# A change to a kernel

A Trainium2 kernel in Tile. Each change is traced through the code before it is run; then its result is given, and at the end why.

## The inputs

From the reference program:

~~~python
D_MODEL = 1024
BATCH = 1
SEQ = 2048
DEPTH = 1
CHUNK = 64
D_MIX = D_MODEL
D_A = D_MIX // 2
D_B = D_MIX - D_A
A_HEADS = 4
A_BLOCK = 128
A_HEAD_DIM = D_A // A_HEADS
B_HEADS = 4
B_DK = D_B // 2
B_DV = D_B
B_HEAD_K = B_DK // B_HEADS
B_HEAD_V = B_DV // B_HEADS
B_GATE_RANK = 16
B_GATE_TAU = 16.0
D_FF = 4 * D_MODEL
D_IN = 2 * D_A + 2 * B_DK + 2 * B_DV + B_GATE_RANK
EPS = 1e-6
kernel_name = "hybrid_gmlp_gla_sqrelu_sandwich"
_drawn_inputs = setup_inputs
def setup_inputs(seed: int = 0) -> dict:
    key = jax.random.key(seed)
    ks = jax.random.split(key, 20)
    n = jax.random.normal
    def gain(k, d):
        return 1.0 + 0.05 * n(k, (DEPTH, d), jnp.float32)
    return {
        "x": n(ks[0], (BATCH, SEQ, D_MODEL), jnp.float32),
        "pre_mix_g": gain(ks[1], D_MODEL),
        "w_in": n(ks[2], (DEPTH, D_MODEL, D_IN), jnp.float32) * D_MODEL ** -0.5,
        "gmlp_ln_g": gain(ks[3], D_A),
        "gmlp_ln_b": 0.02 * n(ks[4], (DEPTH, D_A), jnp.float32),
        "gmlp_ws": n(ks[5], (DEPTH, A_HEADS, A_BLOCK, A_BLOCK), jnp.float32) * A_BLOCK ** -0.5,
        "gmlp_bs": 1.0 + 0.1 * n(ks[6], (DEPTH, A_HEADS, A_BLOCK), jnp.float32),
        "gmlp_out_g": gain(ks[7], D_A),
        "gla_gate_w": n(ks[8], (DEPTH, B_GATE_RANK, B_DK), jnp.float32) * B_GATE_RANK ** -0.5,
        "gla_gate_b": 0.5 * n(ks[9], (DEPTH, B_DK), jnp.float32),
        "gla_out_g": gain(ks[10], B_DV),
        "w_out": n(ks[11], (DEPTH, D_MIX, D_MODEL), jnp.float32) * D_MIX ** -0.5,
        "post_mix_g": gain(ks[12], D_MODEL),
        "pre_ff_g": gain(ks[13], D_MODEL),
        "w_ff1": n(ks[14], (DEPTH, D_MODEL, D_FF), jnp.float32) * D_MODEL ** -0.5,
        "w_ff2": n(ks[15], (DEPTH, D_FF, D_MODEL), jnp.float32) * D_FF ** -0.5,
        "post_ff_g": gain(ks[16], D_MODEL),
    }
def setup_inputs(seed=0):
    import zlib
    import numpy as np
    out = dict(_drawn_inputs(seed))
    spreads = {}
    factors = {'gmlp_ln_g': 10.357,
     'gmlp_ln_b': 25.083,
     'gla_out_g': 2.869,
     'gmlp_bs': 3.854,
     'gmlp_out_g': 2.971}
    for name, (base, spread) in spreads.items():
        noise = np.random.default_rng([zlib.crc32(name.encode()), seed]).standard_normal(out[name].shape)
        drawn = base * np.exp(spread * noise) if base else spread * noise
        out[name] = __import__('jax').numpy.asarray(drawn.astype(out[name].dtype))
    for name, factor in factors.items():
        out[name] = (out[name] * factor).astype(out[name].dtype)
    return out
~~~

## The kernel

This version passes the check below. Parts that the changes do not touch are left out, as marked.

~~~python
from contextlib import ExitStack
import numpy as np
import concourse.bass as bass
import concourse.tile as tile
from concourse import mybir
from concourse._compat import with_exitstack
F32 = mybir.dt.float32
F32R = mybir.dt.float32r
U32 = mybir.dt.uint32
AF = mybir.ActivationFunctionType
ALU = mybir.AluOpType
PSUM = bass.MemoryType.PSUM
DRAM = bass.MemoryType.DRAM
P = 128
D = 1024
S = 2048
KT = D // P
DFF = 4 * D
EPS = 1e-6
TB = 512
NB = S // TB
TPB = TB // P
NT = S // P
NBIG = 36
# ... lines 25 to 36 stand in the diff
    "k": [(1280, 256)],
    "g": [(2048, 512)],
    "v": [(512, 512)],
    "u": [(0, 512)],
}
class Jobs:
    def __init__(self):
        self.queue = []
        self.active = []
        self.now = 0
    def add(self, *jobs):
        self.queue.extend(jobs)
    def step(self):
        for j, (fn, most) in enumerate(self.queue):
            if len(self.active) >= 4:
                break
            if sum(x[0] == most for x in self.active) < most:
                self.active.append([most, fn(), 0])
                self.queue.pop(j)
                break
        for x in self.active:
            if x[2] <= self.now:
                wait = next(x[1], None)
                if wait is None:
                    self.active.remove(x)
                else:
                    x[2] = self.now + wait
                return True
        return False
    def tick(self, steps=1):
        self.now += 1
        for _ in range(steps):
            self.step()
    def drain(self):
        while self.queue or self.active:
            if not self.step():
                self.now += 1
@with_exitstack
def trunk(
    ctx: ExitStack, tc, x, xt, pre_mix_g, w_in, ln_g, ln_b, wst, bst, out_g, gate_w, gate_b,
    w_out, post_mix_g, pre_ff_g, w1, w2, post_ff_g, tri, sel, mask, ident_in, out,
):
    nc = tc.nc
    v, a, pe, pool, dma = nc.vector, nc.scalar, nc.tensor, nc.gpsimd, nc.sync
    ctx.enter_context(tc.manual_schedule(engines={mybir.EngineType.PE}))
    cst = ctx.enter_context(tc.tile_pool(name="cst", bufs=1))
# ... lines 83 to 94 stand in the diff
    dma.dma_start(gpre, pre_mix_g)
    ident = cst.tile([P, P], F32, name="ident")
    outg = cst.tile([P, KT], F32, name="outg")
    fgt = cst.tile([P, KT], F32, name="fgt")
    def slot(name, dt=F32, tag="big"):
        return big.tile([P, 512], dt, name=name, tag=tag, bufs=4 if tag == "four" else NBIG)
    def split_lo(out_lo, src, hi):
        v.tensor_tensor(out_lo, src, hi.bitcast(F32), ALU.subtract)
    def mm3(ps, ahi, alo, bhi, blo, start, stop):
        pe.matmul(ps, ahi, blo, start=start, stop=False)
        pe.matmul(ps, ahi, bhi, start=False, stop=False)
        pe.matmul(ps, alo, bhi, start=False, stop=stop)
    def bank(name, tag="mx"):
        return ps.tile([P, 512], F32, name=name, tag=tag)
    def rsqrt(small, ss, n, scale, name):
        r = small.tile([P, n], F32, name=f"rs_{name}", tag="rs", bufs=6)
        v.tensor_scalar(r, ss, scale, EPS, ALU.mult, ALU.add)
        pool.tensor_tensor(r, r, mhalf[:, :n], ALU.pow)
        return r
    lng = mix.tile([P, 512], F32, name="lng")
    lnb = mix.tile([P, 512], F32, name="lnb")
    gw = mix.tile([16, 256], F32, name="gw")
    gb = mix.tile([P, 256], F32, name="gb")
    wt = mix.tile([P, 512], F32, name="wt")
    bs = mix.tile([P, 4], F32, name="bs")
    msk = mix.tile([P, P], U32, name="msk")
    trif = mix.tile([P, 260], F32, name="trif")
    trir = mix.tile([P, 260], F32R, name="trir")
    stm = [mix.tile([P, 512], F32, name=f"stm{i}") for i in range(2)]
    qtm = [mix.tile([P, 512], F32, name=f"qtm{i}") for i in range(2)]
    pg = wp.tile([P, D], F32, name="pg", tag="pg")
    def consts():
        dma.dma_start(ident, ident_in)
        dma.dma_start(gw, gate_w)
        dma.dma_start(gb, gate_b.partition_broadcast(P))
        dma.dma_start(msk, mask)
        dma.dma_start(trif[:, 0:256], tri)
        dma.dma_start(trif[:, 256:258], sel)
        dma.dma_start(lng, ln_g.partition_broadcast(P))
        dma.dma_start(lnb, ln_b.partition_broadcast(P))
        dma.dma_start(wt, wst)
        dma.dma_start(bs, bst)
        dma.dma_start(outg, out_g)
        dma.dma_start(fgt, pre_ff_g)
        dma.dma_start(pg, post_mix_g.partition_broadcast(P))
        v.tensor_copy(trir[:, 0:258], trif[:, 0:258])
        v.memset(wt.rearrange("p (h i) -> p h i", h=4)[64:P, :, 0:64], 0.0)
        for s in stm + qtm:
            v.memset(s, 0.0)
    def stage(name):
        return wp.tile([P, 512], F32, name=name, tag="ws", bufs=NS)
    loads = {}
    def load_y(b, k):
        xs = stage(f"xt_{b}_{k}")
        dma.dma_start(xs, xt[k * P:(k + 1) * P, b * TB:(b + 1) * TB])
        hi, lo = slot(f"yh_{b}_{k}", F32R), slot(f"yl_{b}_{k}", F32R)
        a.activation(hi, xs, AF.Copy, scale=gpre[:, k:k + 1])
        v.scalar_tensor_tensor(lo, xs, gpre[:, k:k + 1], hi.bitcast(F32), ALU.mult, ALU.subtract)
        return hi, lo
    def load_w(name, src, cols, k, gain=None):
        st = stage(f"ws_{name}_{k}")
        at = 0
        for c0, c in cols:
# ... lines 158 to 165 stand in the diff
            split_lo(lo, st, hi)
        else:
            a.activation(hi, st, AF.Copy, scale=gain)
            v.scalar_tensor_tensor(lo, st, gain, hi.bitcast(F32), ALU.mult, ALU.subtract)
        return hi, lo
    def product(name, ks, lhs, rhs, evac, steps=1, before=None):
        pss = None
        for k in ks:
            if before:
                before(k)
            wh, wl = rhs(k)
            lh = [lhs(k, t) for t in range(TPB)]
            if pss is None:
                pss = [bank(f"pp_{name}_{t}", "mm") for t in range(TPB)]
            for t in range(TPB):
                mm3(pss[t][:, :wh.shape[-1]], *lh[t], wh, wl, k == ks[0], k == ks[-1])
            if k == ks[-1]:
                for t in range(TPB):
                    evac(t, pss[t][:, :wh.shape[-1]])
            jobs.tick(steps)
    def stats_x(b):
        ss = mix.tile([P, 2, TPB], F32, name=f"ssx{b}", tag="ssx", bufs=2)
        for t in range(TPB):
            for hf in range(2):
                xr = stage(f"xr_{b}_{t}_{hf}")
                i = b * TPB + t
                dma.dma_start(xr, x[i * P:(i + 1) * P, hf * 512:(hf + 1) * 512])
                a.activation(xr, xr, AF.Square, accum_out=ss[:, hf, t:t + 1])
                if (t, hf) != (TPB - 1, 1):
                    yield
        s1, s2 = ss[:, 0, :], ss[:, 1, :]
        v.tensor_tensor(s1, s1, s2, ALU.add)
        r = mix.tile([P, TPB], F32, name=f"rx{b}", tag="rx", bufs=2)
        v.tensor_scalar(r, s1, 1.0 / D, EPS, ALU.mult, ALU.add)
        pool.tensor_tensor(r, r, mhalf[:, :TPB], ALU.pow)
        rx[b] = r
    jobs = Jobs()
    rx = {}
    ys = {}
    z = {}
    ab = {}
    state = None
    def put(i, src, part):
        pt = bank(f"pt{i}_{part}")
        for k in range(4):
            pe.transpose(pt[:, k * P:(k + 1) * P], src[:, k * P:(k + 1) * P], ident)
        hi, lo = slot(f"abh{i}_{part}", F32R), slot(f"abl{i}_{part}", F32R)
        a.copy(hi, pt)
        split_lo(lo, pt, hi)
        ab[i, part] = (hi, lo)
    table = None
    def lookup(out_, in_, func, **kw):
        nonlocal table
        both = func in (AF.Exp, AF.Ln)
        pre = None
        if both and table != "ln":
            pre = tc.keep_in_program_order(a.preload_act_table_set("natural_log_exp_and_others"))
        r = a.activation(out_, in_, func, **kw)
        if pre is not None:
            tc.keep_in_program_order(r)
        if func != AF.Copy:
            table = "ln" if both else func
    def gla(i):
        nonlocal state
        qlr, kk, vb, sg = z.pop(("q", i)), z.pop(("k", i)), z.pop(("vb", i)), z.pop(("g", i))
        p0 = bank(f"lt{i}")
        pe.transpose(p0[0:16, 0:P], qlr[:, 256:272], ident)
        lrt = mix.tile([16, P], F32, name=f"lrt{i}", tag="lrt", bufs=2)
        v.tensor_copy(lrt, p0[0:16, 0:P])
        yield 1
        p1 = bank(f"gt{i}")
        pe.matmul(p1[:, 0:256], lrt, gw, start=True, stop=True)
        xs = mix.tile([P, 256], F32, name=f"xs{i}", tag="xs", bufs=2)
        v.tensor_tensor(xs, p1[:, 0:256], gb, ALU.add)
        e = mix.tile([P, 256], F32, name=f"e{i}", tag="e", bufs=2)
        a.activation(e, xs, AF.Abs)
        lookup(e, e, AF.Exp, scale=-1.0)
        lookup(e, e, AF.Ln, bias=1.0)
        v.scalar_tensor_tensor(xs, xs, 0.0, e, ALU.min, ALU.subtract)
        lah = mix.tile([P, 256], F32R, name=f"lah{i}", tag="lah", bufs=2)
        lal = mix.tile([P, 256], F32R, name=f"lal{i}", tag="lal", bufs=2)
        v.tensor_copy(lah, xs)
        split_lo(lal, xs, lah)
        yield 3
        p2 = bank(f"cm{i}")
        for n, m in ((0, 0), (256, P)):
            pe.matmul(p2[:, n:n + 256], trir[:, m:m + P], lal, start=True, stop=False)
            pe.matmul(p2[:, n:n + 256], trir[:, m:m + P], lah, start=False, stop=True)
        p3 = bank(f"dc{i}")
        for hf in range(2):
            sl = slice(hf * P, (hf + 1) * P)
            pe.matmul(p3[:, 2 * hf:2 * hf + 2], lal[:, sl], trir[:, 256:258], start=True, stop=False)
            pe.matmul(p3[:, 2 * hf:2 * hf + 2], lah[:, sl], trir[:, 256:258], start=False, stop=True)
# ... lines 259 to 262 left out
        lookup(e1, p2[:, 0:256], AF.Exp)
        lookup(e2, p2[:, 0:256], AF.Exp, scale=-1.0)
        lookup(e3, p2[:, 256:512], AF.Exp)
# ... lines 266 to 269 left out
        v.scalar_tensor_tensor(qe, qlr[:, 0:256], 0.125, e1, ALU.mult, ALU.mult)
        v.tensor_tensor(ke, kk, e2, ALU.mult)
        pool.tensor_tensor(kd, kk, e3, ALU.mult)
        yield 2
        p4 = bank(f"qk{i}")
# ... lines 275 to 278 left out
        a.copy(kt, p4[:, 256:512])
# ... lines 280 to 282 left out
        a.copy(qv[0:64, :, 0, :], pv[0:64])
        v.tensor_copy(qv[64:P, :, 1, :], pv[64:P])
        yield 1
        p5 = bank(f"sc{i}")
        for hf in range(2):
            sl = slice(hf * 256, (hf + 1) * 256)
            pe.matmul(p5[:, sl], kt[:, hf * P:(hf + 1) * P], qt[:, sl], start=True, stop=True)
        sm = stm[i % 2]
        v.copy_predicated(
            sm.rearrange("p (h i) -> p h i", h=4), msk.unsqueeze(1).broadcast_to([P, 4, P]),
            p5.rearrange("p (h i) -> p h i", h=4),
        )
        before = state
        if before is not None:
            sp = mix.tile([P, 256], F32, name=f"sp{i}", tag="sp", bufs=2)
            for hf in range(2):
                v.tensor_scalar(sp[:, hf * P:(hf + 1) * P], before[:, hf * P:(hf + 1) * P],
                                dec[:, 2 * hf:2 * hf + 1], None, ALU.mult)
        if i < NT - 1:
            p7 = bank(f"up{i}")
# ... lines 303 to 306 left out
            state = mix.tile([P, 256], F32, name=f"st{i}", tag="st", bufs=2)
            for hf in range(2):
                sl = slice(hf * P, (hf + 1) * P)
                if before is None:
                    v.tensor_copy(state[:, sl], p7[:, sl])
                else:
                    v.scalar_tensor_tensor(state[:, sl], before[:, sl], dec[:, 2 * hf + 1:2 * hf + 2],
                                           p7[:, sl], ALU.mult, ALU.add)
        yield 2
        p6 = bank(f"o{i}")
        for h in range(4):
            hs, hf = slice(h * P, (h + 1) * P), h // 2
            pe.matmul(p6[:, hs], sm[:, hs], vb[:, hs], start=True, stop=before is None)
            if before is not None:
                pe.matmul(p6[:, hs], qt[:, hs], sp[:, hf * P:(hf + 1) * P], start=False, stop=True)
        ss = mix.tile([P, 4], F32, name=f"sso{i}", tag="sso", bufs=2)
        for h in range(4):
            a.activation(jk(i, h), p6[:, h * P:(h + 1) * P], AF.Square,
                         accum_out=ss[:, h:h + 1])
        r = rsqrt(mix, ss, 4, 1.0 / P, f"o{i}")
        for h in range(4):
            hs = slice(h * P, (h + 1) * P)
            v.scalar_tensor_tensor(sg[:, hs], p6[:, hs], r[:, h:h + 1], sg[:, hs], ALU.mult, ALU.mult)
        yield 2
        put(i, sg, 1)
    def jk(i, h):
        return mix.tile([P, P], F32, name=f"jo{i}_{h}", tag="jo", bufs=1)
    def spatial(i):
        vv = z["v", i]
        st = mix.tile([P, 6], F32, name=f"bn{i}", tag="bn", bufs=2)
        v.bn_stats(st, vv)
        mv = mix.tile([P, 2], F32, name=f"mv{i}", tag="mv", bufs=2)
        v.bn_aggr(mv, st)
        r = rsqrt(mix, mv[:, 1:2], 1, 1.0, f"v{i}")
        v.scalar_tensor_tensor(vv, vv, mv[:, 0:1], lng, ALU.subtract, ALU.mult)
        v.scalar_tensor_tensor(vv, vv, r, lnb, ALU.mult, ALU.add)
        yield 2
        p0 = bank(f"mixd{i}")
        for h in range(4):
            hs = slice(h * P, (h + 1) * P)
            pe.matmul(p0[:, hs], wt[:, hs], vv[:, hs], start=True, stop=True)
        v.tensor_tensor(
            vv.rearrange("p (h c) -> p h c", h=4), p0.rearrange("p (h c) -> p h c", h=4),
            bs.unsqueeze(2).broadcast_to([P, 4, P]), ALU.add,
        )
        ab[i, 3] = True
    def gate(i):
        u, vv = z.pop(("u", i)), z.pop(("v", i))
        v.tensor_tensor(u, u, vv, ALU.mult)
        ss = mix.tile([P, 1], F32, name=f"ssa{i}", tag="ssa", bufs=2)
        a.activation(vv, u, AF.Square, accum_out=ss)
        r = rsqrt(mix, ss, 1, 1.0 / 512, f"a{i}")
        v.tensor_scalar(u, u, r, None, ALU.mult)
        yield 2
        put(i, u, 0)
    def finish(b, part):
        while b >= 0 and any((i, part) not in ab for i in range(b * TPB, (b + 1) * TPB)):
            if not jobs.step():
                jobs.now += 1
    mm_out = {}
    def out_evac(b, hf):
        def go(t, pst):
            i = b * TPB + t
            if hf == 0:
                h = wp.tile([P, D], F32, name=f"h{i}", tag="h", bufs=4)
                ss = wp.tile([P, 2], F32, name=f"ssm{i}", tag="ssm", bufs=5)
                mm_out[i] = (h, ss)
            h, ss = mm_out[i]
            cs = slice(hf * 512, (hf + 1) * 512)
            a.activation(h[:, cs], pst, AF.Square, accum_out=ss[:, hf:hf + 1])
            v.tensor_tensor(h[:, cs], pst, pg[:, cs], ALU.mult)
        return go
    def hpost(i):
        b, t = i // TPB, i % TPB
        h, ss = mm_out.pop(i)
        po_, tag, n = (f, "acc", 2) if i in (NT - 4, NT - 3) else (wp, "xr", 4)
        xr = po_.tile([P, D], F32, name=f"xq{i}", tag=tag, bufs=n)
        with tc.issue_after(loads[f"{min(b + 1, NB - 1)}_k"]):
            dma.dma_start(xr, x[i * P:(i + 1) * P, :])
        v.tensor_tensor(ss[:, 0:1], ss[:, 0:1], ss[:, 1:2], ALU.add)
        r = rsqrt(wp, ss[:, 0:1], 1, 1.0 / D, f"m{i}")
        v.scalar_tensor_tensor(h, h, r, xr, ALU.mult, ALU.add)
        dma.dma_start(h_d[i], h)
        a.activation(xr, h, AF.Square, accum_out=ss[:, 1:2])
        r = rsqrt(wp, ss[:, 1:2], 1, 1.0 / D, f"h{i}")
        a.activation(xr, h, AF.Copy, scale=r)
        yield LATER if i >= NT - 2 else 3
        for hf in range(2):
            pt = bank(f"ht{i}_{hf}")
            for k in range(4):
                c = hf * 512 + k * P
                pe.transpose(pt[:, k * P:(k + 1) * P], xr[:, c:c + P], ident)
            hs = wp.tile([P, 512], F32, name=f"hts{i}_{hf}", tag="hts", bufs=2)
            v.tensor_tensor(
                hs.rearrange("p (k t) -> p k t", k=4), pt.rearrange("p (k t) -> p k t", k=4),
                fgt[:, hf * 4:hf * 4 + 4].unsqueeze(2).broadcast_to([P, 4, P]), ALU.mult,
            )
            dma.dma_start(ht_d[b][:, hf * 4:hf * 4 + 4, t * P:(t + 1) * P],
                          hs.rearrange("p (k t) -> p k t", k=4))
            if hf == 0:
                yield 1
        ab[i, 2] = True
    def row(t):
        return slice(t * P, (t + 1) * P)
    def out_proj(b, steps=2):
        def before(hf, k):
            if k == 0:
                finish(b, 0)
            if k == 3:
                finish(b - 1, 2)
        for hf in range(2):
            product(
                f"o{b}_{hf}", [4, 5, 6, 7, 0, 1, 2, 3],
                lambda k, t: tuple(z_[:, row(k % 4)] for z_ in ab[b * TPB + t, k // 4]),
                lambda k: load_w(f"o{b}_{hf}", w_out, [(hf * 512, 512)], k, outg[:, k:k + 1]),
                out_evac(b, hf), steps, lambda k: before(hf, k),
            )
    def y(b):
        def part(k, t):
            if (b, k) not in ys:
                ys[b, k] = load_y(b, k)
            return tuple(z_[:, row(t)] for z_ in ys[b, k])
        return part
    def keep(b, key, func):
        def go(t, pst):
            i = b * TPB + t
            if key in "qk":
                zt = mix.tile([P, pst.shape[-1]], F32, name=f"z{key}_{i}", tag=f"z{key}", bufs=4)
            else:
                zt = slot(f"z{key}_{i}", tag="four" if key == "g" else "big")
            if func is None:
                v.tensor_scalar(zt, pst, rx[b][:, t:t + 1], None, ALU.mult)
            else:
                lookup(zt, pst, func, scale=rx[b][:, t:t + 1])
            z[key, i] = zt
        return go
    def group(b, g, func, before=None):
        product(f"{b}_{g}", range(KT), y(b), lambda k: load_w(f"{b}_{g}", w_in, GROUPS[g], k),
                keep(b, g, func), 2, before)
    for b in range(NB):
        tiles = range(b * TPB, (b + 1) * TPB)
        if b == 0:
            stats = stats_x(0)
            def before_g(k):
                if k >= 4:
                    next(stats, None)
                    next(stats, None)
            group(b, "g", AF.Silu, before_g)
        group(b, "vb", AF.Copy)
        if b == 0:
            with tc.issue_after(loads["0_vb"]):
                consts()
        group(b, "q", None)
        group(b, "k", None)
        if b > 0:
            group(b, "g", AF.Silu, lambda k: finish(b - 1, 1) if k == KT - 1 else None)
        jobs.add(*((lambda i=i: gla(i), 2) for i in tiles))
        if b > 0:
            out_proj(b - 1)
            jobs.add(*((lambda i=i - TPB: hpost(i), 3) for i in tiles))
        group(b, "v", AF.Gelu_apprx_tanh)
        jobs.add(*((lambda i=i: spatial(i), 4) for i in tiles))
        if b < NB - 1:
            stats = stats_x(b + 1)
            def before_u(k):
                next(stats, None)
                if k > 0:
                    ys[b + 1, k - 1] = load_y(b + 1, k - 1)
            group(b, "u", AF.Gelu_apprx_tanh, before_u)
            ys[b + 1, KT - 1] = load_y(b + 1, KT - 1)
        else:
            group(b, "u", AF.Gelu_apprx_tanh)
        finish(b, 3)
        jobs.add(*((lambda i=i: gate(i), 4) for i in tiles))
# ... lines 481 to 678 stand in the diff
    mid = 64
    tri = np.zeros((P, 256), np.float32)
    tri[:, :P] = np.where((i >= mid) & (j >= mid) & (j <= i), 1 / tau, 0) - np.where(
        (i < mid) & (j > i) & (j < mid), 1 / tau, 0
    )
    tri[:, P:] = np.where(j > i, 1 / tau, 0)
    sel = np.zeros((P, 2), np.float32)
    sel[:mid, 0] = 1 / tau
    sel[:, 1] = 1 / tau
    mask = (j <= i).astype(np.uint32)
    return tri, sel, mask, np.eye(P, dtype=np.float32)
def kernel(x, pre_mix_g, w_in, gmlp_ln_g, gmlp_ln_b, gmlp_ws, gmlp_bs, gmlp_out_g, gla_gate_w, gla_gate_b,
           gla_out_g, w_out, post_mix_g, pre_ff_g, w_ff1, w_ff2, post_ff_g):
    import concourse.bacc as bacc
    from concourse.bass_utils import run_bass_kernel_spmd
    def c(z):
        return np.ascontiguousarray(z)
    x2 = c(np.asarray(x)[0])
    tri, sel, mask, ident = _constants()
    ins = {
        "x": x2,
        "xt": c(x2.T),
        "pre_mix_g": c(np.asarray(pre_mix_g)[0].reshape(KT, P).T),
        "w_in": c(np.asarray(w_in)[0]),
        "ln_g": c(np.asarray(gmlp_ln_g)[0]),
        "ln_b": c(np.asarray(gmlp_ln_b)[0]),
        "wst": c(np.asarray(gmlp_ws)[0].transpose(2, 0, 1).reshape(P, 512)),
        "bst": c(np.asarray(gmlp_bs)[0].T),
        "out_g": c(np.concatenate([np.asarray(gmlp_out_g)[0], np.asarray(gla_out_g)[0]]).reshape(KT, P).T),
        "gate_w": c(np.asarray(gla_gate_w)[0]),
        "gate_b": c(np.asarray(gla_gate_b)[0]),
        "w_out": c(np.asarray(w_out)[0]),
        "post_mix_g": c(np.asarray(post_mix_g)[0]),
        "pre_ff_g": c(np.asarray(pre_ff_g)[0].reshape(KT, P).T),
        "w1": c(np.asarray(w_ff1)[0].reshape(KT, P, DFF // P, P).transpose(2, 1, 0, 3).reshape(DFF // P, P, D)),
        "w2": c(np.asarray(w_ff2)[0]),
        "post_ff_g": c(np.asarray(post_ff_g)[0]),
        "tri": tri,
        "sel": sel,
        "mask": mask,
        "ident": ident,
    }
    nc = bacc.Bacc("TRN2", target_bir_lowering=False, num_devices=1)
    aps = [nc.dram_tensor(f"in_{n}", z.shape, mybir.dt.from_np(z.dtype), kind="ExternalInput").ap()
           for n, z in ins.items()]
    out = nc.dram_tensor("out_0", (S, D), F32, kind="ExternalOutput").ap()
    with tile.TileContext(nc) as tc:
        trunk(tc, *aps, out)
    r = run_bass_kernel_spmd(nc, [{f"in_{n}": z for n, z in ins.items()}], core_ids=[0])
    return r.results[0]["out_0"].reshape(1, S, D)
~~~

## The check

Each version is built for the chip and then run in the instruction-level simulator with its race detector on. The run must end, and the outputs must be finite and agree with the reference within bounds. A version can fail by a data race, a semaphore race, a deadlock, NaN or inf, wrong values, a read of memory that it has not written, or a refusal by the build. The simulator fills memory that was never written with NaN and refuses most reads of bytes that still belong to an earlier tile. Tile gives a tile its slot at its first write; tiles of one tag take their slots in the order in which the code first writes them, while other ready work may be reordered; a deadlock over slots is found when the kernel is built. The race detector takes semaphore waits and drains, with what follows from them, as order. Queue order serves between TensorE's matmuls and transposes, except in the row-tile case below; on another engine it does not order a compute instruction's write after an earlier compute instruction's read, whatever the distance. It also counts as data races, when nothing orders them, two engines on one PSUM bank and 32-partition quadrant, reads included; two matmuls from different row tiles of one tiling mode into one bank and quadrant; and two Pool instructions in which different Q7 cores both read or both write the same 16 partitions, the cores being counted from each operand's start partition. A wait on an engine's compute instruction covers its earlier compute instructions. Most reads of SBUF or PSUM bytes last written under another tensor's name are refused, padding included.

## Change 1, to the kernel above

~~~diff
--- before.py
+++ after.py
@@ -25,12 +25,14 @@
 NW = 6
 NS = 5
 NQ = 16
-PASSES = [(0, 640), (640, 768), (1408, 640)]
-HM = 384
-DELAY = 3
-LASTV = 1
-AT = (0, 2)
+RP = 1024
+NP = S // RP
+H = RP // 2
+NPAIR = H // P
+NC = NQ // 2
+NSP = 36
 LATER = 6
+WINO = (("a11", "b11"), ("a12", "b21"), ("s2", "t2"), ("s3", "t3"), ("a22", "t4"), ("s1", "t1"), ("s4", "b22"))
 GROUPS = {
     "vb": [(1536, 512)],
     "q": [(1024, 256), (2560, 16)],
@@ -83,12 +85,16 @@
     dram = ctx.enter_context(tc.tile_pool(name="dram", bufs=1, space=DRAM))
     ps = ctx.enter_context(tc.tile_pool(name="ps", bufs=4, space=PSUM))
     wp = ctx.enter_context(tc.tile_pool(name="wp", bufs=1, reuse_waits="tile"))
+    wqp = ctx.enter_context(ExitStack())
+    wq = wqp.enter_context(tc.tile_pool(name="wq", bufs=1, side="right", reuse_waits="tile"))
     bigp = ctx.enter_context(ExitStack())
     big = bigp.enter_context(tc.tile_pool(name="big", bufs=1, reuse_waits="tile"))
     mixp = ctx.enter_context(ExitStack())
     mix = mixp.enter_context(tc.tile_pool(name="mix", bufs=1, side="right", reuse_waits="tile"))
     h_d = [dram.tile([P, D], F32, name=f"h_d{i}") for i in range(NT)]
     ht_d = [dram.tile([P, KT, TB], F32, name=f"ht_d{b}") for b in range(NB)]
+    f_d = [[dram.tile([P, 2, D], F32, name=f"f_d{p}_{q}") for q in range(NQ)] for p in range(NP)]
+    t_d = [{key: dram.tile([P, 2, 2, 512], F32, name=f"t_d{c}_{key}") for _, key in WINO} for c in range(NC)]
     mhalf = cst.tile([P, 4], F32, name="mhalf")
     v.memset(mhalf, -0.5)
     gpre = cst.tile([P, KT], F32, name="gpre")
@@ -158,8 +164,8 @@
             last = dma.dma_start(st[:, at:at + c], src[k * P:(k + 1) * P, c0:c0 + c])
             at += c
         loads[name] = last.ins
-        hi = wp.tile([P, 512], F32R, name=f"wh_{name}_{k}", tag="wh", bufs=NW)
-        lo = wp.tile([P, 512], F32R, name=f"wl_{name}_{k}", tag="wl", bufs=NW)
+        hi = wq.tile([P, 512], F32R, name=f"wh_{name}_{k}", tag="wh", bufs=NW)
+        lo = wq.tile([P, 512], F32R, name=f"wl_{name}_{k}", tag="wl", bufs=NW)
         hi, lo, st = hi[:, :at], lo[:, :at], st[:, :at]
         if gain is None:
             a.copy(hi, st)
@@ -481,198 +487,251 @@
     out_proj(NB - 1, 4)
     mixp.close()
     bigp.close()
-    f = ctx.enter_context(tc.tile_pool(name="f", bufs=1, reuse_waits="tile"))
-    fr = ctx.enter_context(tc.tile_pool(name="fr", bufs=1, side="right", reuse_waits="tile"))
-    pfg = wp.tile([P, D], F32, name="pfg", tag="pg")
-    dma.dma_start(pfg, post_ff_g.partition_broadcast(P))
+    f1p = ctx.enter_context(ExitStack())
+    f = f1p.enter_context(tc.tile_pool(name="f", bufs=1, reuse_waits="tile"))
+    fr = f1p.enter_context(tc.tile_pool(name="fr", bufs=1, side="right", reuse_waits="tile"))
     jobs.add(*((lambda i=i: hpost(i), 4) for i in tiles))
     ht = {}
+    def plus(eng, out_, x_, y_):
+        eng.tensor_tensor(out_, x_, y_, ALU.add)
     def minus(eng, out_, x_, y_):
         eng.tensor_tensor(out_, x_, y_, ALU.subtract)
+    def right_sums(part, t1, t2):
+        def one():
+            minus(pool, t1, part["b12"], part["b11"])
+            minus(v, t2, part["b22"], t1)
+            part["t1"], part["t2"] = t1, t2
+        def three():
+            part["t3"] = part["b12"]
+            minus(pool, part["t3"], part["b22"], part["b12"])
+        def four():
+            part["t4"] = part["b21"]
+            minus(v, part["t4"], part["b21"], part["t2"])
+        return {"t2": one, "t3": three, "t4": four}
+    RIGHT = [key for _, key in WINO]
     def load_ht(p, ks):
-        t0, n = PASSES[p]
-        h = n // 2
-        part = {}
+        parts, steps = {}, {}
         for k in ks:
+            part = parts[k] = {}
             for c in range(2):
                 st = wp.tile([P, D], F32, name=f"hs{p}_{k}_{c}", tag="xr", bufs=4)
-                at = t0
-                while at < t0 + n:
-                    b, o = at // TB, at % TB
-                    m = min(TB - o, t0 + n - at)
-                    dma.dma_start(st[:, at - t0:at - t0 + m], ht_d[b][:, k + 4 * c, o:o + m])
-                    at += m
-                part[f"b{c + 1}1", k], part[f"b{c + 1}2", k] = st[:, 0:h], st[:, h:n]
-            for key in ("t1", "t2"):
-                part[key, k] = fr.tile([P, HM], F32, name=f"{key}_{p}_{k}", tag="c", bufs=5)[:, :h]
-        for key in ("b11", "t2", "b21", "t3", "t4", "t1", "b22"):
+                for n in range(2):
+                    dma.dma_start(st[:, n * H:(n + 1) * H], ht_d[2 * p + n][:, k + 4 * c, :])
+                part[f"b{c + 1}1"], part[f"b{c + 1}2"] = st[:, 0:H], st[:, H:RP]
+            steps[k] = right_sums(part, stage(f"t1_{p}_{k}"), stage(f"t2_{p}_{k}"))
+        for key in RIGHT:
             for k in ks:
-                if key == "t2":
-                    minus(pool, part["t1", k], part["b12", k], part["b11", k])
-                    minus(v, part["t2", k], part["b22", k], part["t1", k])
-                if key == "t3":
-                    part["t3", k] = part["b12", k]
-                    minus(pool, part["t3", k], part["b22", k], part["b12", k])
-                if key == "t4":
-                    part["t4", k] = part["b21", k]
-                    minus(v, part["t4", k], part["b21", k], part["t2", k])
+                if key in steps[k]:
+                    steps[k][key]()
             for k in ks:
                 po_, tag = (fr, "hta") if k < 2 else (f, "htb")
-                hi = po_.tile([P, HM], F32R, name=f"hh{p}_{k}_{key}", tag=tag, bufs=28)[:, :h]
-                lo = po_.tile([P, HM], F32R, name=f"hl{p}_{k}_{key}", tag=tag, bufs=28)[:, :h]
-                a.copy(hi, part[key, k])
-                split_lo(lo, part[key, k], hi)
+                hi = po_.tile([P, H], F32R, name=f"hh{p}_{k}_{key}", tag=tag, bufs=28)
+                lo = po_.tile([P, H], F32R, name=f"hl{p}_{k}_{key}", tag=tag, bufs=28)
+                a.copy(hi, parts[k][key])
+                split_lo(lo, parts[k][key], hi)
                 ht[p, key, k] = (hi, lo)
     lhs = {}
-    def left(name, x_, eng):
-        hi = wp.tile([P, 512], F32R, name=f"wh_{name}", tag="wh", bufs=NW)
-        lo = wp.tile([P, 512], F32R, name=f"wl_{name}", tag="wl", bufs=NW)
-        a.copy(hi, x_)
-        minus(eng, lo, x_, hi.bitcast(F32))
-        return hi, lo
     def prep(p, q):
         w = []
         for n in range(2):
             st = wp.tile([P, D], F32, name=f"w1s{p}_{q}_{n}", tag="xr", bufs=4)
             dma.dma_start(st, w1[2 * q + n])
             w += [st[:, 0:512], st[:, 512:D]]
-        a11, a12, a21, a22 = w
-        s1, s2, s3, s4 = (stage(f"s{p}_{q}_{j}") for j in range(4))
-        pool.tensor_tensor(s1, a21, a22, ALU.add)
-        minus(pool, s2, s1, a11)
-        minus(pool, s3, a11, a21)
-        minus(pool, s4, a12, s2)
-        parts = zip(("a11", "s2", "a12", "s3", "a22", "s1", "s4"), (a11, s2, a12, s3, a22, s1, s4))
-        for name, x_ in parts:
-            lhs[p, q, name] = left(f"{p}_{q}_{name}", x_, pool if p and q == 0 else v)
+        part = dict(zip(("a11", "a12", "a21", "a22"), w))
+        s1, s2 = (stage(f"s{p}_{q}_{j}") for j in range(2))
+        plus(pool, s1, part["a21"], part["a22"])
+        minus(pool, s2, s1, part["a11"])
+        part["s1"], part["s2"] = s1, s2
+        for name, _ in WINO:
+            if name == "s3":
+                part["s3"] = part["a21"]
+                minus(pool, part["s3"], part["a11"], part["a21"])
+            if name == "s4":
+                part["s4"] = part["a12"]
+                minus(pool, part["s4"], part["a12"], s2)
+            hi = wq.tile([P, 512], F32R, name=f"wh_{p}_{q}_{name}", tag="wh", bufs=NW)
+            lo = wq.tile([P, 512], F32R, name=f"wl_{p}_{q}_{name}", tag="wl", bufs=NW)
+            a.copy(hi, part[name])
+            split_lo(lo, part[name], hi)
+            lhs[p, q, name] = hi, lo
     def ff1(p, q):
-        h = PASSES[p][1] // 2
         if (p, q, "a11") not in lhs:
             prep(p, q)
         banks = {}
-        def prod(name, key):
+        def part(name, key, ks):
+            hi, lo = lhs[p, q, name]
+            if name not in banks:
+                banks[name] = bank(f"pf{p}_{q}_{name}", "mm")
+            for k in ks:
+                sl = slice(k * P, (k + 1) * P)
+                mm3(banks[name], hi[:, sl], lo[:, sl], *ht[p, key, k], k == 0, k == 3)
+        def prod(n):
+            name, key = WINO[n]
             if name not in banks:
                 part(name, key, range(4))
             jobs.tick(2)
             return banks[name]
-        def part(name, key, ks):
-            hi, lo = lhs[p, q, name]
-            ps_ = banks.setdefault(name, None)
-            if ps_ is None:
-                ps_ = banks[name] = bank(f"pf{p}_{q}_{name}", "mm")[:, :h]
-            for k in ks:
-                sl = slice(k * P, (k + 1) * P)
-                mm3(ps_, hi[:, sl], lo[:, sl], *ht[p, key, k], k == 0, k == 3)
-        def plus(out_, x_, y_):
-            v.tensor_tensor(out_, x_, y_, ALU.add)
-        def temp(name):
-            return fr.tile([P, HM], F32, name=f"c{p}_{q}_{name}", tag="c", bufs=5)[:, :h]
-        fh = [f.tile([P, 2 * HM], F32R, name=f"fh{p}_{q}_{n}", tag="fh", bufs=2) for n in range(2)]
-        fl = [f.tile([P, 2 * HM], F32R, name=f"fl{p}_{q}_{n}", tag="fl", bufs=2) for n in range(2)]
-        def finish_f(x_, n, j):
-            js = slice(j * h, (j + 1) * h)
+        ux = wp.tile([P, D], F32, name=f"ux{p}_{q}", tag="h", bufs=4)
+        uy = wp.tile([P, D], F32, name=f"uy{p}_{q}", tag="h", bufs=4)
+        u1, u4, u2, u3 = ux[:, 0:H], ux[:, H:RP], uy[:, 0:H], uy[:, H:RP]
+        def square(x_):
             a.activation(x_, x_, AF.Relu)
             a.activation(x_, x_, AF.Square)
-            a.copy(fh[n][:, js], x_)
-            split_lo(fl[n][:, js], x_, fh[n][:, js])
         if q == 0:
-            first = (("a11", "b11"), ("s2", "t2"), ("a12", "b21"), ("s3", "t3"))
             for ks in ((0, 1), (2, 3)):
-                for name, key in first:
+                for name, key in WINO[:4]:
                     part(name, key, ks)
-        u1, u2, u3, u4 = temp("u1"), temp("u2"), temp("u3"), temp("u4")
-        a.copy(u1, prod("a11", "b11"))
-        plus(u2, u1, prod("s2", "t2"))
-        plus(u1, u1, prod("a12", "b21"))
-        finish_f(u1, 0, 0)
-        plus(u3, u2, prod("s3", "t3"))
-        plus(u4, u3, prod("a22", "t4"))
-        finish_f(u4, 1, 0)
-        p5 = prod("s1", "t1")
-        plus(u2, u2, p5)
-        plus(u3, u3, p5)
-        finish_f(u3, 1, 1)
-        plus(u2, u2, prod("s4", "b22"))
-        finish_f(u2, 0, 1)
-        return list(zip(fh, fl))
-    def tail(i, x_, r, p):
-        if p + 1 < len(PASSES):
-            hr = [stage(f"hr{i}_{hf}") for hf in range(2)]
-        else:
-            hrow = wp.tile([P, D], F32, name=f"hr{i}", tag="xr", bufs=4)
-            hr = [hrow[:, 0:512], hrow[:, 512:D]]
-        for hf in range(2):
-            dma.dma_start(hr[hf], h_d[i][:, hf * 512:(hf + 1) * 512])
-        eng = v if i >= NT - LASTV else pool
-        for hf in range(2):
-            cs = slice(hf * 512, (hf + 1) * 512)
-            eng.tensor_tensor(x_[:, cs], x_[:, cs], pfg[:, cs], ALU.mult)
-        for hf in range(2):
-            cs = slice(hf * 512, (hf + 1) * 512)
-            v.scalar_tensor_tensor(hr[hf], x_[:, cs], r, hr[hf], ALU.mult, ALU.add)
-            dma.dma_start(out[i * P:(i + 1) * P, cs], hr[hf])
-        yield 0
-    tails = []
+        p1 = prod(0)
+        a.copy(u2, p1)
+        p2 = prod(1)
+        plus(v, u1, u2, p2)
+        square(u1)
+        plus(v, u2, u2, prod(2))
+        plus(v, u3, u2, prod(3))
+        plus(v, u4, u3, prod(4))
+        square(u4)
+        dma.dma_start(f_d[p][q][:, 0, :], ux)
+        p5 = prod(5)
+        plus(v, u3, u3, p5)
+        square(u3)
+        plus(v, u2, u2, p5)
+        plus(v, u2, u2, prod(6))
+        square(u2)
+        dma.dma_start(f_d[p][q][:, 1, :], uy)
+    def prep_right(q):
+        c, kk = q // 2, q % 2
+        w = []
+        for n in range(2):
+            st = wp.tile([P, D], F32, name=f"w2s{q}_{n}", tag="xr", bufs=4)
+            i = 2 * q + n
+            dma.dma_start(st, w2[i * P:(i + 1) * P, :])
+            w += [st[:, 0:512], st[:, 512:D]]
+        part = dict(zip(("b11", "b12", "b21", "b22"), w))
+        steps = right_sums(part, stage(f"v1_{q}"), stage(f"v2_{q}"))
+        for key in RIGHT:
+            if key in steps:
+                steps[key]()
+            ts = f.tile([P, 2, 512], F32R, name=f"ts{q}_{key}", tag="tst", bufs=2)
+            a.copy(ts[:, 0, :], part[key])
+            split_lo(ts[:, 1, :], part[key], ts[:, 0, :])
+            dma.dma_start(t_d[c][key][:, kk, :, :], ts.bitcast(F32))
     load_ht(0, (0, 1))
     prep(0, 0)
     load_ht(0, (2, 3))
-    for p in range(len(PASSES)):
-        t0, nt = PASSES[p][0] // P, PASSES[p][1] // P
-        acc = [None] * nt
+    for p in range(NP):
         for q in range(NQ):
-            fs = ff1(p, q)
-            w2s = []
-            for n in range(2):
-                c = 2 * q + n
-                w2h = f.tile([P, D], F32R, name=f"w2h{p}_{c}", tag="w2h", bufs=2)
-                w2l = f.tile([P, D], F32R, name=f"w2l{p}_{c}", tag="w2l", bufs=2)
-                if (p, q) == (0, 0):
-                    cuts = [(slice(at, at + 512), stage(f"w2s{p}_{c}_{at}")) for at in (0, 512)]
+            ff1(p, q)
+            if q % 2:
+                prep_right((p * NQ + q) // 2)
+            if q == NQ - 1 and p + 1 < NP:
+                jobs.drain()
+                prep(p + 1, 0)
+                load_ht(p + 1, (0, 1))
+                load_ht(p + 1, (2, 3))
+    f1p.close()
+    wqp.close()
+    g = ctx.enter_context(tc.tile_pool(name="g", bufs=1, reuse_waits="tile"))
+    ga = ctx.enter_context(tc.tile_pool(name="ga", bufs=1, side="right", reuse_waits="tile"))
+    gt = ctx.enter_context(tc.tile_pool(name="gt", bufs=1, side="right", reuse_waits="tile"))
+    gb_ = ctx.enter_context(tc.tile_pool(name="gb", bufs=1, side="right", reuse_waits="tile"))
+    pfg = wp.tile([P, D], F32, name="pfg", tag="pg")
+    dma.dma_start(pfg, post_ff_g.partition_broadcast(P))
+    left, acc = {}, {}
+    def load_f(p, c):
+        parts = []
+        for kk in range(2):
+            fx = wp.tile([P, D], F32, name=f"fx{p}_{c}_{kk}", tag="xr", bufs=4)
+            fy = wp.tile([P, D], F32, name=f"fy{p}_{c}_{kk}", tag="xr", bufs=4)
+            q = 2 * c + kk
+            dma.dma_start(fx, f_d[p][q][:, 0, :])
+            dma.dma_start(fy, f_d[p][q][:, 1, :])
+            parts.append({"a11": fx[:, 0:H], "a12": fx[:, H:RP], "a21": fy[:, 0:H], "a22": fy[:, H:RP]})
+        for kk, part in enumerate(parts):
+            s1, s2 = (stage(f"r{p}_{c}_{kk}_{j}") for j in range(2))
+            plus(pool, s1, part["a21"], part["a22"])
+            minus(pool, s2, s1, part["a11"])
+            part["s1"], part["s2"] = s1, s2
+        for name, _ in WINO:
+            for kk, part in enumerate(parts):
+                if name == "s3":
+                    part["s3"] = part["a21"]
+                    minus(pool, part["s3"], part["a11"], part["a21"])
+                if name == "s4":
+                    part["s4"] = part["a12"]
+                    minus(pool, part["s4"], part["a12"], part["s2"])
+            for kk, part in enumerate(parts):
+                hi = g.tile([P, H], F32R, name=f"sh{p}_{c}_{kk}_{name}", tag="s", bufs=NSP)
+                lo = g.tile([P, H], F32R, name=f"sl{p}_{c}_{kk}_{name}", tag="s", bufs=NSP)
+                a.copy(hi, part[name])
+                split_lo(lo, part[name], hi)
+                left[p, c, name, kk] = hi, lo
+    def new_acc(p, n, r):
+        po_, bufs = (ga, 12) if n < 3 else (gb_, 16)
+        acc[p, n, r] = po_.tile([P, 512], F32, name=f"acc{p}_{n}_{r}", tag="acc", bufs=bufs)
+        return acc[p, n, r]
+    def norm(p, i, x_, ss, late):
+        hr = wp.tile([P, D], F32, name=f"hr{i}", tag="h", bufs=4)
+        dma.dma_start(hr, h_d[i])
+        v.tensor_tensor(ss[:, 0:1], ss[:, 0:1], ss[:, 1:2], ALU.add)
+        r = rsqrt(g, ss[:, 0:1], 1, 1.0 / D, f"f{i}")
+        for hf in range(2):
+            cs = slice(hf * 512, (hf + 1) * 512)
+            v.scalar_tensor_tensor(x_[hf], x_[hf], r, pfg[:, cs], ALU.mult, ALU.mult)
+            plus(v if late else pool, hr[:, cs], hr[:, cs], x_[hf])
+            dma.dma_start(out[i * P:(i + 1) * P, cs], hr[:, cs])
+    def square_sum(x_, ss):
+        jq = g.tile([P, 512], F32, name=f"jq{bank_no[0]}", tag="jq", bufs=1)
+        bank_no[0] += 1
+        a.activation(jq, x_, AF.Square, accum_out=ss)
+    bank_no = [0]
+    def ff2(p, c):
+        last = c == NC - 1
+        sums = {}
+        for n, (name, key) in enumerate(WINO):
+            tt = gt.tile([P, 2, 2, 512], F32R, name=f"tt{p}_{c}_{key}", tag="tt", bufs=3)
+            dma.dma_start(tt.bitcast(F32), t_d[c][key])
+            for r in range(NPAIR):
+                if last and n == 0:
+                    for m in range(2):
+                        sums[r, m] = g.tile([P, 2], F32, name=f"ssf{p}_{r}_{m}", tag="ssf", bufs=8)
+                if last and n in (1, 2):
+                    plus(pool, acc[p, n, r], acc[p, n, r], acc[p, 0, r])
+                if last and n in (3, 4):
+                    plus(pool, acc[p, n, r], acc[p, n, r], acc[p, n - 1, r])
+                ps_ = bank(f"po{p}_{c}_{n}_{r}", "mm" if bank_no[0] % 2 else "mx")
+                bank_no[0] += 1
+                rs = slice(r * P, (r + 1) * P)
+                for kk in range(2):
+                    hi, lo = left[p, c, name, kk]
+                    mm3(ps_, hi[:, rs], lo[:, rs], tt[:, kk, 0, :], tt[:, kk, 1, :], kk == 0, kk == 1)
+                if c == 0:
+                    a.copy(new_acc(p, n, r), ps_)
                 else:
-                    cuts = [(slice(0, D), wp.tile([P, D], F32, name=f"w2s{p}_{c}", tag="xr", bufs=4))]
-                for cs, st in cuts:
-                    dma.dma_start(st, w2[c * P:(c + 1) * P, cs])
-                    a.copy(w2h[:, cs], st)
-                    minus(pool if p and q == 0 and n == 1 else v, w2l[:, cs], st, w2h[:, cs].bitcast(F32))
-                w2s.append((w2h, w2l))
-            if q == NQ - 1 and p + 1 < len(PASSES):
-                prep(p + 1, 0)
-            if q == NQ - 1 and p + 1 < len(PASSES) and AT[0] < 0:
-                load_ht(p + 1, (0, 1))
-            for t in range(nt):
-                i = t0 + t
-                last = q == NQ - 1
-                if q == 0:
-                    if t < 4:
-                        acc[t] = wp.tile([P, D], F32, name=f"acc{i}", tag="h", bufs=4)
-                    else:
-                        acc[t] = f.tile([P, D], F32, name=f"acc{i}", tag="acc", bufs=2)
-                if last:
-                    ss = f.tile([P, 2], F32, name=f"ssf{i}", tag="ssf", bufs=6)
-                for hf in range(2):
-                    cs = slice(hf * 512, (hf + 1) * 512)
-                    po = bank(f"po{q}_{i}_{hf}")
-                    for n in range(2):
-                        mm3(po, fs[n][0][:, row(t)], fs[n][1][:, row(t)], w2s[n][0][:, cs], w2s[n][1][:, cs],
-                            n == 0, n == 1)
-                    jobs.tick(1)
-                    if q == 0:
-                        a.copy(acc[t][:, cs], po)
-                    else:
-                        v.tensor_tensor(acc[t][:, cs], acc[t][:, cs], po, ALU.add)
-                    if last:
-                        a.activation(po, acc[t][:, cs], AF.Square, accum_out=ss[:, hf:hf + 1])
-                if last:
-                    v.tensor_tensor(ss[:, 0:1], ss[:, 0:1], ss[:, 1:2], ALU.add)
-                    r = rsqrt(f, ss[:, 0:1], 1, 1.0 / D, f"f{i}")
-                    tails.append(lambda i=i, x_=acc[t], r=r, p=p: tail(i, x_, r, p))
-                    if t >= DELAY or p + 1 == len(PASSES):
-                        next(tails.pop(0)(), None)
-                    if p + 1 < len(PASSES) and t in AT:
-                        k = 2 * AT.index(t)
-                        load_ht(p + 1, (k, k + 1))
-        jobs.add(*((x_, 1) for x_ in tails))
-        tails = []
+                    plus(v, acc[p, n, r], acc[p, n, r], ps_)
+                if not last:
+                    continue
+                x_ = acc[p, n, r]
+                i, j = p * 2 * NPAIR + r, p * 2 * NPAIR + NPAIR + r
+                late = p == NP - 1 and r >= NPAIR - 2
+                if n == 1:
+                    square_sum(x_, sums[r, 0][:, 0:1])
+                elif n == 4:
+                    square_sum(x_, sums[r, 1][:, 0:1])
+                elif n == 5:
+                    plus(pool, acc[p, 3, r], acc[p, 3, r], x_)
+                    plus(pool, acc[p, 2, r], acc[p, 2, r], x_)
+                    plus(pool, acc[p, 6, r], acc[p, 6, r], acc[p, 2, r])
+                    square_sum(acc[p, 3, r], sums[r, 1][:, 1:2])
+                    norm(p, j, (acc[p, 4, r], acc[p, 3, r]), sums[r, 1], late)
+                elif n == 6:
+                    square_sum(x_, sums[r, 0][:, 1:2])
+                    norm(p, i, (acc[p, 1, r], x_), sums[r, 0], late)
+    steps = [(p, c) for p in range(NP) for c in range(NC)]
+    load_f(*steps[0])
+    for n, pc in enumerate(steps):
+        if n + 1 < len(steps):
+            load_f(*steps[n + 1])
+        ff2(*pc)
 def _constants():
     tau = 16.0
     j, i = np.arange(P)[:, None], np.arange(P)[None, :]
~~~

### Trace

1. The diff, hunk by hunk.
- Constants: `RP`=1024, `NP`=2, `H`=512, `NPAIR`=4, `NC`=8, `NSP`=36, and the order table `WINO`.
- Pools: new right-side pool `wq`; DRAM tiles `f_d` (2×16) and `t_d` (8×7).
- `load_w`: tags `wh`, `wl` move from `wp` to `wq`.
- First FF stage: `load_ht` with 512-wide tiles, `prep`, `ff1` writing `f_d` through tag `h`, `prep_right` writing `t_d` through tag `tst`.
- Second FF stage: pools `g`, `ga`, `gt`, `gb`; `load_f`, `ff2`, `norm`, `square_sum`; banks alternate `mm`/`mx`.

2. A removed name still in use. The unchanged `hpost` has `po_, tag, n = (f, "acc", 2) if i in (NT - 4, NT - 3)`. Pool `f` still exists when these jobs run, so tiles 12 and 13 take 2×4096 B there. `f1p.close()` comes after `jobs.drain()` at p=0, q=15, so no job touches `f` once it is closed.

3. SBUF, first stage, bytes per partition.
- `wp`: `pg` 4096, `ws` 5×2048=10240, `h` 16384, `ssm` about 160, `xr` 16384, `hts` 4096, `rs` about 192: 51552.
- `wq`: 12×2048=24576. `cst`: about 640.
- `fr` `hta`: 28×2048=57344. `f`: `htb` 57344, `acc` 8192, `tst` 2×4096=8192.
- Total: 51552+24576+640+57344+73728=207840.
The Trainium skill, "SBUF — State Buffer", gives about 208 KiB usable. The margin is about 5,000 B, so it fits.

4. SBUF, second stage. `wp`+`cst` 52192; `g`: `s` 36×2048=73728, `jq` 2048, `ssf` 256, `rs` 192; `ga` 12×2048=24576; `gt` 3×8192=24576; `gb` 16×2048=32768. Sum: 52192+76224+24576+24576+32768=210336. That leaves about 2,500 B under about 212,800, with `wq` released by `wqp.close()`. It fits narrowly, on the padding assumed.

5. Are `ht_d` blocks written before `load_ht` reads them? p=0 reads `ht_d[0]`, `ht_d[1]`; `finish(b - 1, 2)` in `out_proj` has traced blocks 0 to 2. p=1 reads `ht_d[2]`, `ht_d[3]` after `jobs.drain()`. Both are covered.

6. Slots in `load_ht(0, (0, 1))`: four `xr` tiles of four, four `ws` tiles of five; apart from these tiles, their readers write only `hta`, 2×7×2=28 tiles of 28. `prep(0, 0)` then writes 7 `wh` tiles into 6 slots. The seventh (`s4`) needs `a11` released, whose matmuls need `htb` from `load_ht(0, (2, 3))`. That call needs four `xr` slots, while `w1s0_0_0` (holding `s4` in `a12`) and, until `a22` is copied, `w1s0_0_1` are held. The first six copies proceed, so `w1s0_0_1` frees; `w1s0_0_0` stays held until `a.copy(hi, part["s4"])`. Three slots remain for `hs0_2_0`, `hs0_2_1`, `hs0_3_0`, `hs0_3_1`.

7. Does that close a cycle? `hs0_3_1` needs a fourth slot. `hs0_2_0` frees once `b11` k=2 and `t3` k=2 are copied into `htb`. Tiles of tag `htb` are first written in code order: b11 k2, b11 k3, b21 k2, then b21 k3, which reads `part["b21"]` of `hs0_3_1`, and only later t3 k2. So t3 k2 comes after b21 k3, and b21 k3 needs `hs0_3_1` loaded. `hs0_2_1` frees only after t4 and b22, later still; `hs0_3_0` after t3 k3. The only other release is `w1s0_0_0`.

8. `w1s0_0_0` frees after the `s4` copy and `split_lo`, which need a `wh` and a `wl` slot. The first to free is `a11`. Its readers in `ff1(0, 0)` are `mm3` for k=0..3 against `ht[0, "b11", k]`. These need only b11 k2 and k3, from `hs0_2_0` and `hs0_3_0`, which are among the three loaded. TensorE order under `manual_schedule`: ks (0,1) for a11, a12, s2, s3 on four `mm` banks, all from `hta`; then ks (2,3) starting with a11/b11. So a11 completes, its slots free, `s4` is copied, `w1s0_0_0` frees, `hs0_3_1` loads. The `htb` copies are traced after the `s4` copy but carry another tag, so they may move ahead of it. The suspicion of step 7 is closed by `for name, key in WINO[:4]` beginning with a11. The `hpost` tiles 14 and 15 in `xr` are first written later, at `jobs.tick(2)`, and queue behind. At p=1 the same chain holds; `htb` frees as q=15 of p=0 ends.

9. `ff1` algebra. u2=P1; u1=P1+P2; u2+=s2·t2; u3=u2+s3·t3; u4=u3+a22·t4 with t4=b21−t2; u3+=s1·t1; u2+=s1·t1+s4·b22. This is Winograd with c11=u1, c21=u4, c22=u3, c12=u2. `ux`=[c11|c21] is token half 0 with feature blocks 2q and 2q+1; `uy`=[u2|u3] is token half 1. In `load_f`, a11, a12 from `fx` and a21, a22 from `fy` thus match rows=tokens, columns=feature blocks. `prep_right` takes b11,b12 from w2 block 2q and b21,b22 from 2q+1, which agrees. `prep_right((p * NQ + q) // 2)` at odd q gives 0..7 then 8..15, filling every `t_d[c][key][:, kk]`.

10. In-place order: s3 overwrites a21 after s1 read it; s4 overwrites a12 after its copy at position 1; t3 overwrites b12 after t1; t4 overwrites b21 after its copy. All follow their reads in trace order, and Tile orders them. Pool operands all start at partition 0 in SBUF.

11. `ff2` last trip: acc1=P2+P1; acc2=P6+P1; acc3=P7+acc2; acc4+=acc3 before P5 joins, giving c21; at n=5 acc3+=P5 (c22), acc2+=P5, acc6+=acc2, then n=6 adds the final product (c12). Tile j gets (acc4, acc3), tile i gets (acc1, acc6). Values are right.

12. Slots of `s`: 28 tiles per step, 36 slots. `load_f(n+1)` takes 8 freely, then needs step n's a11 tiles, freed by `ff2(n)` matmuls, which need banks evacuated by work under other tags. `acc`: 12 and 16 tiles per p; p=1's first writes need p=0's releases, all traced earlier in `ff2(0, 7)`. `norm` takes `h` slots freed by its own output DMA. No cycle appears.

13. The `tt` load. `tt = gt.tile([P, 2, 2, 512], F32R, ...)` is written by `dma.dma_start(tt.bitcast(F32), t_d[c][key])` and read as F32R by `mm3`. The Trainium skill, "DMA: Bandwidth & Descriptors", says a float32r destination always casts and a cast needs GpSimd's queue; the bitcast makes both sides F32, so the sync queue is legal on that count. But this is the one F32R matmul operand whose last writer writes it as plain F32. Every other one, `trir` included (`v.tensor_copy(trir[:, 0:258], trif[:, 0:258])` after an F32 DMA), is produced by an engine writing an F32R output, which rounds. Here the instruction feeding the float32r matmul is an F32-typed DMA, so the producer's type does not show a rounded value, although the bytes were rounded before `t_d`. Whether the build checks the producer, the Trainium skill does not say; the detour taken for `trir` points to such a check.

14. Weighing. Slots, values and ordering close; space fits with about 2,500 B spare in the second stage. The open items are both build-time: the F32-typed DMA into an F32R matmul operand (step 13), met on every schedule, and the thin space margin. A slot deadlock in step 8 is possible only if reordering is narrower than stated. The forecast is a refusal by the build, with a pass as the next most likely result.

Verdict before the run: the build refuses it (chance of passing: 36 in 100).

### Result

The version deadlocked.

~~~text
DeadlockException: Deadlock detected!
Tile wh_1_0_s4_11013 (needed by I-11015, InstTensorCopy from kernel.py::554) is waiting for a slot of tag 'wh' of pool 'wq' (bufs=6); all of that tag's slots are held by wh_1_0_a11_10987, wh_1_0_a12_10991, wh_1_0_a22_11004, wh_1_0_s1_11008, wh_1_0_s2_10995, wh_1_0_s3_11000.
Tile hs1_1_1_11028 (needed by I-11029, InstDMACopy from kernel.py::519) is waiting for a slot of tag 'xr' of pool 'wp' (bufs=4); all of that tag's slots are held by hs1_0_0_11017, hs1_0_1_11020, hs1_1_0_11025, w1s1_0_0_10979.
If the tiles on a line above must be live at the same time, raise bufs= for their tag or give some of them another tag.
  line 784, in kernel: with tile.TileContext(nc) as tc:
~~~

## Trying a fix

Tag `wh` has six slots, held by `a11`, `a12`, `s2`, `s3`, `a22` and `s1` of `prep(1, 0)`; `wh_1_0_s4` waits. Its source is `a12`, half of `w1s1_0_0`, which holds one `xr` slot; `hs1_0_0`, `hs1_0_1` and `hs1_1_0` hold the others, so `hs1_1_1` waits. In `ff1(1, 0)` TensorE reaches a12/b21 at k=1, which needs `hs1_1_1`, before a11/b11 at k=2 and 3, which would free `a11`. The change's `prep(p + 1, 0)` ahead of `load_ht(p + 1, (0, 1))` sets this off; p=0 uses the other order, so step 8's claim of the same chain fails. The repair must get k=0 and 1 through `xr` before `w1s1_0_0` pins a slot. Swapping the two calls does that without adding space.

~~~diff
--- before.py
+++ after.py
@@ -626,6 +626,6 @@
             if q == NQ - 1 and p + 1 < NP:
                 jobs.drain()
+                load_ht(p + 1, (0, 1))
                 prep(p + 1, 0)
-                load_ht(p + 1, (0, 1))
                 load_ht(p + 1, (2, 3))
     f1p.close()
~~~

All four `xr` tiles of k=0 and 1 now empty into `hta` before `w1s1_0_0` arrives. Then `hs1_2_0`, `hs1_2_1` and `hs1_3_0` take three slots, enough for b11 at k=2 and 3, so `a11` frees, `s4` is copied and `hs1_3_1` loads, as at p=0. No byte count changes. The risks are what the deadlock hid: the second stage's slots, and the F32-typed DMA into the F32R tile `tt`. A pass is somewhat likelier than not. Chance of passing: 66 in 100.

The patched version passed the check.

The pass confirms that loading k=0 and 1 before `prep(p + 1, 0)` cures the deadlock; the patched version was not run on a chip. That prep's `w1` tiles now take their `xr` slots after the four tiles of k=0 and 1. "The repair must" is too strong: a seventh slot for both `wh` and `wl` in the first FF stage would also release `w1s1_0_0`, provided that the 4096 more bytes fit. "All four `xr` tiles of k=0 and 1 now empty" is false: `w1s1_0_0` can take the first slot that frees.

## Why change 1 failed

The rule comes from the code's slot counts: `prep` writes seven `wh` tiles into `bufs=NW` (6), so the seventh waits for a11's last matmul, and whatever its source holds in another tag stays held.

The kernel before the change also put seven tiles into six slots. It was protected by `s1, s2, s3, s4 = (stage(f"s{p}_{q}_{j}") for j in range(4))`: s4 lived in `ws`, so both `w1s` tiles were free after the first six copies.

On a chip. The build stops while the instructions are being ordered, so no program exists and nothing reaches a chip.

The trace in hindsight. Step 8 went wrong at "At p=1 the same chain holds". Steps 6 to 8 followed the chain for p=0, where `load_ht(0, (0, 1))` precedes `prep(0, 0)`, and assumed the same order at p=1, although the printed loop of the change had the two calls the other way round. Step 14's "possible only if reordering is narrower than stated" is therefore false, and so is its "Slots, values and ordering close", as far as slots go.

Step 13 inferred a check of the producer from the detour taken for `trir`. The patched version leaves `dma.dma_start(tt.bitcast(F32), t_d[c][key])` as it was and passed, so no part of the check refuses that load. The sums of steps 3 and 4 (207840, 210336) recount correctly, and the pass shows that the space suffices.

To carry over. When a helper writes more tiles of a tag than it has slots and holds another tag's tile in place until its last write, run the slot count at every call site. A prologue and a loop-boundary call in a different order are separate cases.
